# A change to a kernel

A Trainium2 kernel in raw Bass. Each change is traced through the code before it is run; then its result is given, and at the end why.

## The inputs

From the reference program:

~~~python
D_MODEL = 1024
BATCH = 1
SEQ = 1024
DEPTH = 2
DEC_BATCH = 8
DEC_SEQ = 1
PAST_LEN = 8192
PAGE_SIZE = 128
D_MIX = D_MODEL
S5_WIDTH = D_MIX // 4
S5_GROUP = 16
S5_GROUPS = S5_WIDTH // S5_GROUP
S5_STATE = 64
S5_DT_MIN = 1e-3
S5_DT_MAX = 1e-1
MLA_HEADS = 8
MLA_NOPE = 64
MLA_ROPE = 32
MLA_V = 64
MLA_WIDTH = MLA_HEADS * MLA_V
MLA_Q_LORA = D_MODEL // 4
MLA_KV_LORA = D_MODEL // 8
MLA_SCALE = (MLA_NOPE + MLA_ROPE) ** -0.5
ROPE_THETA = 10000.0
GLA_HEADS = 4
GLA_WIDTH = D_MIX - S5_WIDTH - MLA_WIDTH
GLA_DV = GLA_WIDTH // GLA_HEADS
GLA_DK = GLA_DV // 2
GLA_GATE_RANK = 16
GLA_GATE_NORM = 16.0
GLA_CHUNK = 64
D_FF = 11 * D_MODEL // 4
CONV_W = 3
QBLOCK = 128
RMS_EPS = 1e-6
NEG_INF = -1e30
IN_SPLITS = (S5_WIDTH, MLA_Q_LORA, MLA_KV_LORA, MLA_ROPE, GLA_HEADS * GLA_DK, GLA_HEADS * GLA_DK, GLA_WIDTH, GLA_GATE_RANK, GLA_WIDTH)
D_IN = sum(IN_SPLITS)
kernel_name = 'hymba_style_s5_mla_gla_convglu_step'
~~~

The reference program's inputs, by name, type and shape:

~~~text
x_prompt: float32 [1, 1024, 1024]
x_sample: float32 [8, 1, 1024]
cache_mla_ckv: float32 [2, 640, 128, 128]
cache_mla_krope: float32 [2, 640, 128, 32]
page_table: int32 [8, 64]
state_s5: float32 [2, 8, 16, 64, 2]
state_gla: float32 [2, 8, 4, 32, 64]
state_ffn_conv: float32 [2, 8, 2, 2816]
norm_mix_g: float32 [2, 1024]
w_in: float32 [2, 1024, 1456]
s5_a_re: float32 [2, 16, 64]
s5_a_im: float32 [2, 16, 64]
s5_log_dt: float32 [2, 16]
s5_b_re: float32 [2, 16, 64, 16]
s5_b_im: float32 [2, 16, 64, 16]
s5_c_re: float32 [2, 16, 16, 64]
s5_c_im: float32 [2, 16, 16, 64]
s5_d: float32 [2, 256]
s5_w_glu: float32 [2, 256, 256]
s5_b_glu: float32 [2, 256]
mla_q_norm_g: float32 [2, 256]
mla_w_qb: float32 [2, 256, 768]
mla_kv_norm_g: float32 [2, 128]
mla_w_uk: float32 [2, 128, 8, 64]
mla_w_uv: float32 [2, 128, 8, 64]
gla_w_gate: float32 [2, 16, 128]
gla_b_gate: float32 [2, 128]
gla_norm_g: float32 [2, 256]
w_out: float32 [2, 1024, 1024]
norm_ffn_g: float32 [2, 1024]
w_ffn_in: float32 [2, 1024, 5632]
ffn_conv_w: float32 [2, 3, 2816]
ffn_conv_b: float32 [2, 2816]
w_ffn_out: float32 [2, 2816, 1024]
norm_final_g: float32 [1024]
~~~

## The kernel

This version passes the check below. Parts that the changes do not touch are left out, as marked.

~~~python
import math
import concourse.bass as bass
from concourse import mybir
F32 = mybir.dt.float32
F32R = mybir.dt.float32r
I32 = mybir.dt.int32
U32 = mybir.dt.uint32
ALU = mybir.AluOpType
ACT = mybir.ActivationFunctionType
AX = mybir.AxisListType.X
P = 128
D_MODEL = 1024
SEQ = 1024
DEPTH = 2
SAMPLES = 8
PAST_LEN = 8192
PAGE = 128
TOKENS = SEQ + SAMPLES
# ... lines 19 to 25 left out
HEADS, NOPE, ROPE, V_DIM, LATENT, Q_LORA = 8, 64, 32, 64, 128, 256
# ... lines 27 to 33 left out
QT = SEQ // P
# ... lines 35 to 53 left out
    def __init__(self, eng, sem, base=0):
        self.eng, self.sem, self.base, self.n = eng, sem, base, 0
    def link(self, ins):
        self.n += 1
        ins.then_inc(self.sem, 1)
        self.eng.wait_ge(self.sem, self.base + self.n)
V_MIX, V_FFN, V_FIN, V_CW, V_CB, V_D, V_BGLU, V_QN, V_KVN, V_BG, V_GN = 0, 8, 16, 24, 90, 112, 114, 116, 118, 119, 120
def n3(t):
    return t.rearrange("p (n j) -> p n j", n=NSPLIT)
class Trunk:
    def __init__(self, nc, I, O, scratch):
        self.nc, self.I, self.O, self.scratch = nc, I, O, scratch
# ... lines 66 to 70 left out
        self.big = sb("big", [P, FT * TOKENS])
# ... lines 72 to 92 left out
        self.rstd = sb("rstd", [P, TOKENS])
# ... lines 94 to 99 left out
        self.small = sb("small", [P, 64])
        self.wg = sb("wg", [GLA_RANK, P])
        self.ps = nc.alloc_psum_tensor("ps", [P, 8, 512], F32)
    def sb(self, name, shape, dt=F32):
        return self.nc.alloc_sbuf_tensor(name, shape, dt)
    def sem(self, name):
        s = self.nc.alloc_semaphore(name)
        self.sems.append(s)
        return s
# ... lines 109 to 115 left out
    def T(self, i, n=1):
        return self.big[:, i * TOKENS:(i + n) * TOKENS]
    def W(self, a, n):
        return self.wring[:, a:a + n]
    def V(self, c, n=1):
        return self.vec[:, c:c + n]
    def psn(self, b):
        return self.ps[:, b:b + NSPLIT, 0:NCOL]
    def product(self, pe, bank, pairs, ready=None):
        last = None
        for k, (lhsT, rhs) in enumerate(pairs):
            if ready:
                ready(k)
            for n in range(NSPLIT):
                last = pe.matmul(self.ps[0:lhsT.shape[1], bank + n, 0:NCOL], lhsT, rhs[:, n * NCOL:(n + 1) * NCOL],
                                 start=(k == 0), stop=(k == len(pairs) - 1))
        return last
    def split_product(self, pe, bank, terms, ready=None):
        last = None
# ... lines 135 to 146 left out
    def setup(self):
        nc, I, ps, xT, hc, big, vec, cst, idx_f = self.nc, self.I, self.ps, self.xT, self.hc, self.big, self.vec, self.cst, self.idx_f
        ident = self.C("ident", P)
# ... lines 150 to 165 left out
        with nc.Block() as block:
# ... lines 167 to 199 left out
            def _(act):
                def squares(half, k):
# ... lines 202 to 204 left out
                    act.activation((self.rstd[:, :] if k == 0 else square[k % 2])[:, cols], xT[:, k, cols], ACT.Square).then_inc(z_sq, 1)
# ... lines 206 to 222 left out
            def _(dve):
# ... lines 224 to 239 left out
                def add(half, k):
# ... lines 241 to 244 left out
                    dve.tensor_tensor(self.rstd[:, cols], self.rstd[:, cols], square[k % 2][:, cols], ALU.add).then_inc(z_sum, 1)
# ... lines 246 to 254 left out
    def project(self):
        nc, ps, xT, hc, rstd, wring, s5par = self.nc, self.ps, self.xT, self.hc, self.rstd, self.wring, self.s5par
        L, T, V, C = self.of_layer, self.T, self.V, self.C
# ... lines 258 to 269 left out
        a_mm = self.sem("a_mm")
        a_ev = self.sem("a_ev")
        a_s5in = self.sem("a_s5in")
        a_s5z = self.sem("a_s5z")
# ... lines 274 to 279 stand in the diff
                 (4, [(C_GV, P, 0)]), (5, [(C_GV + P, P, 0)]), (6, [(C_GR, P, 0)]), (7, [(C_GR + P, P, 0)]),
                 (8, [(C_GLOW, GLA_RANK, 0)])]
        cols = [sum(n for _, n, _ in parts) for _, parts in tiles]
# ... lines 283 to 291 left out
        w_in = L("w_in").rearrange("(k p) n -> p k n", p=P)
        ones, ident = C("ones"), C("ident", P)
# ... lines 294 to 299 left out
        big = self.big
# ... lines 301 to 308 left out
        Z, G = self.Z, self.G
        b256 = lambda a: a.unsqueeze(2).to_broadcast([P, S5_GROUPS, S5_CH])
        sg, nsg = C("sign"), C("nsign")
        with nc.Block() as block:
            @block.gpsimd
            def _(pool):
# ... lines 315 to 317 left out
                for name, src in par_in.items():
                    for half in range(2):
                        pool.dma_start(par(name)[half * 64:half * 64 + 64, :], src).then_inc(a_s5in, 16)
                        n += 1
                pool.dma_start(par("DT"), L("s5_log_dt").partition_broadcast(P)).then_inc(a_s5in, 16)
                b_re, b_im = (L(x).rearrange("g p c -> p g c") for x in ("s5_b_re", "s5_b_im"))
                for half, (x, y) in enumerate(((b_re, b_im), (b_im, b_re))):
                    pool.dma_start(B[half * 64:half * 64 + 64], x).then_inc(a_s5in, 16)
                    pool.dma_start(Bsw[half * 64:half * 64 + 64], y).then_inc(a_s5in, 16)
                c_re, c_im = (L(x).rearrange("g c p -> (g c) p") for x in ("s5_c_re", "s5_c_im"))
                for m in range(2):
                    for o, (x, y) in enumerate(((c_re, c_im), (c_im, c_re))):
                        pool.dma_start(craw[:, o, m, 0:64], x[m * P:(m + 1) * P]).then_inc(a_s5in, 16)
                        pool.dma_start(craw[:, o, m, 64:128], y[m * P:(m + 1) * P]).then_inc(a_s5in, 16)
                for dst, name, k in ((V_FFN, "norm_ffn_g", KT), (V_D, "s5_d", 2), (V_BGLU, "s5_b_glu", 2),
                                     (V_QN, "mla_q_norm_g", 2), (V_KVN, "mla_kv_norm_g", 1), (V_BG, "gla_b_gate", 1),
                                     (V_GN, "gla_norm_g", 2), (V_CB, "ffn_conv_b", FT)):
# ... lines 335 to 340 stand in the diff
                sp.dma_start(V(V_MIX, KT), L("norm_mix_g").rearrange("(k p) -> p k", p=P)).then_inc(a_vec, 16)
                sp.dma_start(self.wg[:, :], L("gla_w_gate")).then_inc(a_gate, 16)
                for m, (_, parts) in enumerate(tiles):
# ... lines 344 to 348 left out
                    for src, n, at in parts:
                        sp.dma_start(slot(m, "raw")[:, :, at:at + n], w_in[:, :, src:src + n]).then_inc(a_w[home[m]], 16)
                sp.wait_ge(a_gate, 16)
            @block.tensor
            def _(pe):
                for m, (dst, parts) in enumerate(tiles):
# ... lines 355 to 357 left out
                    if m >= 2:
                        pe.wait_ge(a_ev, m - 1)
                    for k in range(KT):
                        if m == 0 and k == 2:
                            pe.wait_ge(a_sq, 1)
# ... lines 363 to 375 stand in the diff
                                last = pe.transpose(ps[:, 6 + o, j * P:(j + 1) * P], craw[:, o, j, :], ident)
                        last.then_inc(a_ct, 1)
            @block.scalar
            def _(act):
                def high_weights(m):
                    act.wait_ge(a_w[home[m]], 16 * sum(len(tiles[j][1]) for j in range(m + 1) if home[j] == home[m]))
                    act.activation(slot(m, "H"), slot(m, "raw"), ACT.Copy).then_inc(a_wh, 1)
                act.activation(T(0), xT[:, KT - 1, :], ACT.Square).then_inc(a_sq, 1)
                act.wait_ge(a_vec, 16)
                def high(k):
                    act.activation(self.inH[:, k, :], xT[:, k, :], ACT.Copy, scale=V(V_MIX + k)).then_inc(a_h, 1)
# ... lines 387 to 391 left out
                high_weights(1)
                act.wait_ge(a_stat, 1)
                act.activation(n3(rstd[:, :]), self.psn(3), ACT.Ln, scale=1.0 / D_MODEL, bias=self.small[:, 20:21]).then_inc(a_var, 1)
                act.wait_ge(a_var, 1)
                act.activation(rstd[:, :], rstd[:, :], ACT.Exp, scale=-0.5).then_inc(a_rs, 1)
                def functions(n):
                    act.wait_ge(a_s5z, n)
                    if n == 1:
                        act.activation(par("dt"), par("DT"), ACT.Exp).then_inc(a_s5e, 1)
                    elif n == 2:
                        act.activation(par("er"), par("x"), ACT.Exp).then_inc(a_s5e, 1)
# ... lines 403 to 413 stand in the diff
                s = Steps(dve, a_dve)
                TT, TS, STT = dve.tensor_tensor, dve.tensor_scalar, dve.scalar_tensor_tensor
                def low_weights(m):
                    dve.wait_ge(a_wh, m + 1)
                    TT(slot(m, "L"), slot(m, "raw"), slot(m, "H"), ALU.subtract).then_inc(a_wl, 1)
                def low(k):
                    dve.wait_ge(a_h, k + 1)
# ... lines 421 to 426 stand in the diff
                    dve.sem_inc(a_s5z, 1)
                def angles():
# ... lines 429 to 437 left out
                    for j, cc in enumerate((c1, c2, 2 * math.pi - c1 - c2)):
                        s.link(STT(par("r"), par("kf"), -cc, par(prev), ALU.mult, ALU.add))
# ... lines 440 to 502 left out
                def outputs(t):
# ... lines 504 to 508 left out
                    src = (self.ck, Bsw) if t == 0 else (G[:, :, t - 1, :], zsw[t % 2])
# ... lines 510 to 525 left out
                for m in range(len(tiles)):
                    drain(m)
# ... lines 528 to 538 left out
                    elif m < 6:
# ... lines 540 to 546 left out
                    elif m < 9:
                        outputs(3 * m - 17)
                        low_weights(m + 2)
# ... lines 550 to 555 stand in the diff
        vt = self.big[:, 18 * TOKENS:18 * TOKENS + 9 * 256].rearrange("p (t c) -> p t c", t=9)
        klt = self.big[:, 18 * TOKENS + 9 * 256:18 * TOKENS + 9 * 256 + SEQ].rearrange("p (t c) -> p t c", t=QT)
        return self.T(13), self.T(14), self.T(15), self.T(16), self.T(17), vt, klt
    def s5_gla(self):
        nc, ps, hc, big = self.nc, self.ps, self.hc, self.big
        L, T, V, C, W, par = self.of_layer, self.T, self.V, self.C, self.W, self.par
        ident, half_swap = C("ident", P), C("half_swap")
# ... lines 563 to 621 left out
        Z, G = self.Z, self.G
# ... lines 623 to 655 left out
        S = [take(256) for _ in range(RING)]
# ... lines 657 to 668 left out
        with nc.Block() as block:
            @block.sync
            def _(sp):
                sp.dma_start(wglu, L("s5_w_glu").rearrange("(k p) c -> p k c", p=P)).then_inc(b_in, 16)
                sp.dma_start(hraw, L("state_s5").rearrange("b g p r -> (b g) (p r)")).then_inc(b_in, 16)
# ... lines 674 to 678 left out
                for s in range(S5_STEP):
                    src = su[:, s * P:(s + 1) * P].rearrange("(g c) k -> c g k", g=16)
                    sp.dma_start(X[16 * s:16 * s + 16, :, SAMPLES:YW], src).then_inc(b_x, 16)
# ... lines 682 to 685 left out
                for t in range(S5_STEP):
                    dst = sy[:, t, :].rearrange("(g c) k -> c g k", g=16)
                    sp.dma_start(dst, Y[16 * t:16 * t + 16, :, :]).then_inc(b_yd, 16)
# ... lines 689 to 693 left out
                sp.dma_start(s0, L("state_gla").rearrange("b h d v -> (h d) b v")).then_inc(c_in, 16)
# ... lines 695 to 697 left out
                sp.dma_start(L("new_s5_sample").rearrange("b g p r -> (b g) (p r)"), hrow[:, 0, :]).then_inc(b_out, 16)
                sp.dma_start(L("new_s5_prompt").rearrange("b g p r -> (b g) (p r)"), hrow[0:16, 1, :]).then_inc(b_out, 16)
# ... lines 700 to 703 left out
                sp.dma_start(L("new_gla_sample").rearrange("b h d v -> (h d) b v"), s0).then_inc(c_out, 16)
                sp.wait_ge(c_st, 2 * NB + 1)
                for h in range(GLA_HEADS):
                    sp.dma_start(L("new_gla_prompt")[0, h], S[2 * NB % RING][32 * h:32 * h + 32, 64 * h:64 * h + 64]).then_inc(c_out, 16)
# ... lines 708 to 719 left out
            def _(pe):
# ... lines 721 to 729 left out
                for t in range(S5_STEP):
                    if t == 6:
                        pe.wait_ge(b_ke, 2)
                    bank = (5, 6, 7, 1)[t // 2]
# ... lines 734 to 743 left out
                self.product(pe, 5, [(self.wg[:, :], T(8)[0:GLA_RANK, :])]).then_inc(b_z, 1)
# ... lines 745 to 782 left out
                pe.transpose(ps[0:16, 6, P:2 * P], h1[:, 0:16], ident).then_inc(b_ht, 1)
# ... lines 784 to 839 left out
                def gate_product(m):
# ... lines 841 to 844 left out
                    self.product(pe, GLU_BANK[m], pairs).then_inc(b_g, 1)
# ... lines 846 to 867 left out
            def _(act):
# ... lines 869 to 887 left out
                act.activation(n3(gate), self.psn(5), ACT.Identity, bias=V(V_BG)).then_inc(b_gz, 1)
# ... lines 889 to 897 left out
                act.activation(soft, soft, ACT.Exp, scale=-1.0).then_inc(b_ga, 1)
                act.wait_ge(b_ga, 2)
                act.activation(soft, soft, ACT.Ln, bias=1.0).then_inc(b_ga, 1)
# ... lines 901 to 917 left out
                act.activation(E, b, ACT.Exp).then_inc(b_ga, 1)
                act.wait_ge(b_pre, 2)
                act.activation(kl, kl, ACT.Exp).then_inc(b_ga, 1)
                act.activation(ke, b, ACT.Exp, scale=-1.0).then_inc(b_ga, 1)
# ... lines 922 to 928 left out
                def sigmoid(m):
                    act.wait_ge(b_g, m + 1)
                    act.activation(n3(sgm[:, m, :]), self.psn(GLU_BANK[m]), ACT.Sigmoid, bias=V(V_BGLU + m)).then_inc(b_sg, 1)
                for n in range(NB + 1):
# ... lines 933 to 937 left out
                    act.activation(sq[0:w], ps[0:w, 6 + n % 2, 0:256], ACT.Square, scale=GLA_DV ** -0.5).then_inc(c_oc, 1)
# ... lines 939 to 952 left out
            def _(dve):
                s = Steps(dve, b_dve)
                STT, TT = dve.scalar_tensor_tensor, dve.tensor_tensor
# ... lines 956 to 1016 left out
                STT(qe, T(2), GLA_DK ** -0.5, E, ALU.mult, ALU.mult).then_inc(b_pre, 1)
# ... lines 1018 to 1022 left out
                TS = dve.tensor_scalar
# ... lines 1024 to 1036 left out
                def residual(m):
# ... lines 1038 to 1041 left out
                    STT(yT[:, m, SEQ:TOKENS], T(m)[:, SEQ:TOKENS], V(V_D + m), yT[:, m, SEQ:TOKENS], ALU.mult, ALU.add).then_inc(b_du, 1)
# ... lines 1043 to 1100 left out
                finish(NB)
    def mla_prompt(self):
        nc, ps, hc, rstd, big = self.nc, self.ps, self.hc, self.rstd, self.big
# ... lines 1104 to 1115 stand in the diff
        d_kp = self.sem("d_kp")
        d_out = self.sem("d_out")
        e_w = [self.sem(f"e_w{i}") for i in range(2)]
# ... lines 1119 to 1155 left out
        self.qs = qs = W(1024, 64).rearrange("p (b h) -> p b h", b=8)
        self.qr = qr = W(1088, 64).rearrange("p (b h) -> p b h", b=8)
        self.ckv_s, self.kpe_s, self.ct_s = W(1184, 8), self.wring[0:ROPE, 1192:1200], self.wring[0:8, 1200:1328]
# ... lines 1159 to 1165 stand in the diff
        KQ = NOPE + ROPE
        PAIRS = HEADS // 2
        NV = 2 * QT
        order = [(z, q) for j in range(4) for z in range(2) for q in (QT - 1 - j, j)]
# ... lines 1170 to 1176 left out
        step_at = {v: j for j, v in enumerate((0, 1, 2, 4, 5, 6, 8, 9, 10, 12))}
# ... lines 1178 to 1188 left out
        def drained(eng, k):
            eng.wait_ge({"A": e_xa, "D": e_xd, "V": e_oe}[kinds[k]], kinds[:k + 1].count(kinds[k]))
# ... lines 1191 to 1204 left out
        with nc.Block() as block:
            @block.sync
            def _(sp):
                for i in range(2):
                    sp.dma_start(T(2 + i), self.I["rope"][i]).then_inc(d_tab, 16)
                def weights(p):
# ... lines 1211 to 1213 left out
                    for k in range(2):
# ... lines 1215 to 1217 left out
                        sp.dma_start(heads(wqr[w][:, k, 0:64]), pair[:, :, NOPE:KQ]).then_inc(e_w[w], 16)
                        swapped = heads(wqr[w][:, k, 64:128])
                        sp.dma_start(swapped[:, :, 0:16], pair[:, :, NOPE + 16:KQ]).then_inc(e_w[w], 16)
# ... lines 1221 to 1239 stand in the diff
                pool.wait_ge(d_kp, 4)
                pool.tensor_copy(self.idx_i[:, :, :], self.idx_f[:, :, :]).then_inc(e_idx, 1)
# ... lines 1242 to 1246 left out
                for i in range(4):
                    at = bass.IndirectOffsetOnAxis(self.idx_i[:, LAPS, i:i + 1].bitcast(U32), 0)
# ... lines 1249 to 1278 stand in the diff
                    if j == 0:
                        pe.wait_ge(e_w[w], W_LOADS * (p // 2 + 1))
                        last = pe.transpose(ps[:, bank, 0:P], wuk[w], ident)
                    elif j in (1, 2, 3):
                        for kk in range(2):
                            last = pe.matmul(ps[:, bank, 0:NCOL], wqn[w][:, kk, :], T(9 + kk)[:, chunk(j - 1)], start=(kk == 0), stop=(kk == 1))
                    elif j in (4, 5, 6):
                        for kk in range(2):
                            last = pe.matmul(ps[:, bank, 0:NCOL], wqr[w][:, kk, :], T(9 + kk)[:, chunk(j - 4)], start=(kk == 0), stop=(kk == 1))
                    elif j in (7, 8):
                        x = T(11)[:, kchunk(j - 7)]
                        last = pe.matmul(ps[:, bank, 0:x.shape[1]], wuk[w], x, start=True, stop=True)
                    else:
                        drained(pe, step_of[p, 0])
                        drained(pe, step_of[p, 3])
                        for z in range(2):
                            last = pe.matmul(ps[:, bank, z * SAMPLES:(z + 1) * SAMPLES], wukT[0:64, z, :], query[w][z][0:NOPE, SEQ:TOKENS],
                                             start=True, stop=True)
                    last.then_inc(e_ax, 1)
                def scores(u):
                    p, z, q = units[u]
# ... lines 1300 to 1306 stand in the diff
                        pe.wait_ge(e_p, u - 1)
                    n = (q + 1) * P
# ... lines 1309 to 1323 left out
                def values(i):
# ... lines 1325 to 1327 left out
                    for w in range(2):
                        pe.transpose(ps[:, VALUES_BANK, (2 * w + 1) * P:(2 * w + 2) * P], rden[i % 2][:, w * P:(w + 1) * P], ident)
                    for at in (first_bank[4 * i + 4] - 1, first_bank[4 * i + 2], first_bank[4 * i + 3] - 1):
                        copied(pe, at)
                    for w, q in ((1, QT - 1 - j), (0, j)):
                        for kb in range(q + 1):
                            for z in range(2):
                                h = 2 * p + z
# ... lines 1336 to 1345 stand in the diff
                drained(pe, 9)
                pe.wait_ge(e_wv, 16)
                for t in range(QT):
# ... lines 1349 to 1351 left out
                pe.wait_ge(e_va, QT // 2)
                pe.wait_ge(e_vd, QT // 2)
                for u in range(NU):
# ... lines 1355 to 1359 left out
                        step(p + 1, step_at[v])
                    if v % 4 == 3:
# ... lines 1362 to 1387 stand in the diff
                    act.wait_ge(e_ax, NS * p + j + 1)
                    for z in range(2):
                        to = query[w][z][0:NOPE, chunk(j - 1)] if j < 4 else keys[w][z][0:NOPE, kchunk(j - 7)]
                        last = act.activation(to, ps[64 * z:64 * z + 64, bank, 0:to.shape[1]], ACT.Copy)
                    last.then_inc(e_xa, 1)
# ... lines 1393 to 1412 left out
                def factors(i):
                    act.wait_ge(e_o, i + 1)
                    if i:
# ... lines 1416 to 1430 stand in the diff
                        factors(u // 4 - 1)
                    copies(u)
                    if u + 2 < NU:
                        exponentials(u + 2)
                    if v in step_at and p + 1 < PAIRS and STEPS[step_at[v]] == "A":
                        drain(p + 1, step_at[v])
                factors(NU // 4 - 1)
            @block.vector
            def _(dve):
                TT, TS, STT = dve.tensor_tensor, dve.tensor_scalar, dve.scalar_tensor_tensor
# ... lines 1441 to 1454 stand in the diff
                    dve.wait_ge(e_ax, NS * p + j + 1)
                    if j == 0:
                        dve.tensor_copy(wukT[0:64, 0, :], ps[0:64, bank, 0:P])
                        dve.tensor_copy(wukT[0:64, 1, :], ps[64:128, bank, 0:P]).then_inc(e_xd, 1)
                    elif j < 7:
                        cols = chunk(j - 4)
                        TT(cosq[:, cols], ps[0:64, bank, 0:NCOL], T(2)[0:64, cols], ALU.mult)
                        last = s.link(TT(sinq[:, cols], ps[64:128, bank, 0:NCOL], T(3)[64:128, cols], ALU.mult))
                        dve.sem_inc(e_xd, 1)
                        if j == 6 and p == 0:
                            for z in range(2):
                                rotated(0, z)
                            rotated_samples(0)
                    else:
                        for z in range(2):
                            h = 2 * p + z
                            last = dve.tensor_copy(qs[:, :, h:h + 1], ps[:, bank, z * SAMPLES:(z + 1) * SAMPLES].unsqueeze(2))
                        last.then_inc(e_xd, 1)
# ... lines 1473 to 1505 left out
                def output(i):
# ... lines 1507 to 1509 left out
                    TT(blocks[:, j:QT - j:QT - 1 - 2 * j, :], ps[:, VALUES_BANK, :].rearrange("p (w x c) -> p w x c", w=2, x=2)[:, :, 0, :],
                       rT.rearrange("p (w c) -> p w c", w=2), ALU.mult).then_inc(e_oe, 1)
                for j in (0, 4, 5, 6, 9):
                    drain(0, j)
                for u in range(3):
                    maxima(u)
# ... lines 1516 to 1522 stand in the diff
                        copies(u)
                    if u and u % 4 == 0:
# ... lines 1525 to 1529 left out
                    if v in step_at and p + 1 < PAIRS and STEPS[step_at[v]] == "D":
                        drain(p + 1, step_at[v])
# ... lines 1532 to 1536 left out
    def mla_sample(self):
        nc, ps, hc, big = self.nc, self.ps, self.hc, self.big
        L, T, V, C, W = self.of_layer, self.T, self.V, self.C, self.W
        ident = C("ident", P)
# ... lines 1541 to 1567 left out
        KB = [self.first_keys + [None] * 4, [None] * SAMPLES]
# ... lines 1569 to 1626 left out
        with nc.Block() as block:
            @block.sync
            def _(sp):
                sp.dma_start(wuv, L("mla_w_uv").rearrange("l h n -> l (h n)")).then_inc(f_wuv, 16)
# ... lines 1631 to 1657 left out
            def _(pe):
                def flip(kind, x, k):
# ... lines 1660 to 1662 left out
                    if kind == "prob":
                        pe.wait_ge(f_p, x + 1)
                        tiles = [prob[:, j * P:(j + 1) * P] for j in range(8)]
                    elif kind == "rot":
                        pe.wait_ge(f_rl, x + 1)
                        tiles = [rord[:, j * P:(j + 1) * P] for j in range(8)]
                    else:
                        slot, z, lap = place(x // 2)
                        pe.wait_ge(f_k[slot][z], 64 * lap + 64)
                        tiles = [KB[slot][4 * z + 2 * k + i][:, (4 * (x % 2) + j) * P:(4 * (x % 2) + j + 1) * P]
# ... lines 1673 to 1710 left out
                pe.matmul(x, W(1088, 64)[0:ROPE], self.kpe_s, start=False, stop=True).then_inc(f_self, 1)
# ... lines 1712 to 1801 left out
            def _(dve):
                TT, TS, STT = dve.tensor_tensor, dve.tensor_scalar, dve.scalar_tensor_tensor
# ... lines 1804 to 1841 left out
                def update(g):
# ... lines 1843 to 1846 left out
                    STT(acc[z], acc[z], alpha[z], ps[:, V_BANK[z], 0:P], ALU.mult, ALU.add).then_inc(f_oc, 1)
# ... lines 1848 to 1880 left out
    def out_and_ffn(self):
        nc, ps, xT, hc, rstd = self.nc, self.ps, self.xT, self.hc, self.rstd
        L, V, C, vec = self.of_layer, self.V, self.C, self.vec
        ident, ones = C("ident", P), C("ones")
# ... lines 1885 to 1959 left out
        with nc.Block() as block:
            @block.sync
            def _(sp):
# ... lines 1963 to 1970 left out
                sp.dma_start(craw, L("state_ffn_conv").rearrange("b i f -> (b i) f")).then_inc(g_in, 16)
# ... lines 1972 to 1985 left out
                sp.dma_start(L("new_conv_sample")[:, 0, :], L("state_ffn_conv")[:, 1, :]).then_inc(g_out, 16)
                sp.wait_ge(g_te, TT_BANKS)
                sp.dma_start(L("new_conv_prompt").rearrange("b i f -> (b i) f"), crow[0:2]).then_inc(g_out, 16)
                sp.dma_start(L("new_conv_sample")[:, 1, :], crow[2:10]).then_inc(g_out, 16)
# ... lines 1990 to 1997 left out
            def _(pe):
# ... lines 1999 to 2022 left out
                def stream_ready(k):
                    if k == 0:
                        pe.wait_ge(o_ev, KT - 1)
                    if k == KT - 1:
# ... lines 2027 to 2029 left out
                        self.product(pe, 0, [(ones, rstd[:, :]), (ones, normed)]).then_inc(g_st, 1)
# ... lines 2031 to 2069 left out
            def _(act):
                def squares(m):
# ... lines 2072 to 2074 left out
                    act.activation(rstd[:, :] if m == 0 else hc[:, 2 + m % 2, :], xT[:, m, :], ACT.Square).then_inc(o_sq, 1)
# ... lines 2076 to 2083 left out
                def stream_high(k):
                    act.activation(sH[:, k, :], xT[:, k, :], ACT.Copy, scale=V(V_FFN + k)).then_inc(g_h, 1)
# ... lines 2086 to 2109 left out
                act.activation(normed, xT[:, KT - 1, :], ACT.Square).then_inc(g_sq, 1)
                act.wait_ge(g_st, 1)
                act.activation(n3(rstd[:, :]), self.psn(0), ACT.Ln, scale=1.0 / D_MODEL, bias=self.small[:, 20:21]).then_inc(g_vc, 1)
                act.wait_ge(g_vc, 1)
                act.activation(rstd[:, :], rstd[:, :], ACT.Exp, scale=-0.5).then_inc(g_rs, 1)
# ... lines 2115 to 2140 left out
                def down_squares(i, parity):
                    if last_pair(i):
                        for n in range(KT - 1):
# ... lines 2144 to 2146 left out
                            act.activation(rstd[:, :] if n == 0 else g[n % 2][:, 2:], xT[:, n, :], ACT.Square).then_inc(g_sq, 1)
                pipeline(act, up, down_squares)
            @block.vector
            def _(dve):
                TT, TS, STT = dve.tensor_tensor, dve.tensor_scalar, dve.scalar_tensor_tensor
# ... lines 2152 to 2154 left out
                def stream_low(k):
                    dve.wait_ge(g_h, k + 1)
                    STT(sL[:, k, :], xT[:, k, :], V(V_FFN + k), sH[:, k, :], ALU.mult, ALU.subtract).then_inc(g_hl, 1)
# ... lines 2158 to 2160 left out
                def add_square(m):
# ... lines 2162 to 2164 left out
                    TT(rstd[:, :], rstd[:, :], hc[:, 2 + m % 2, :], ALU.add).then_inc(o_sum, 1)
# ... lines 2166 to 2172 left out
                for m in range(KT):
# ... lines 2174 to 2176 left out
                    TT(n3(xT[:, m, :]), n3(xT[:, m, :]), self.psn(out_bank(m)), ALU.add).then_inc(o_ev, 1)
# ... lines 2178 to 2191 left out
                def up(i, parity):
                    for t in range(2):
# ... lines 2194 to 2198 left out
                        TT(n3(g[t][:, 2:]), self.psn(3), n3(rstd[:, :]), ALU.mult).then_inc(g_gc, 1)
# ... lines 2200 to 2207 left out
                        STT(cs, cbuf[:, bass.ds(f, 1), :, 0], w[0], cs, ALU.mult, ALU.add).then_inc(g_conv, 1)
# ... lines 2209 to 2215 left out
                        TT(n3(c), self.psn(0), n3(c), ALU.mult).then_inc(g_vc, 1)
# ... lines 2217 to 2226 left out
                def add(n):
# ... lines 2228 to 2230 left out
                    TT(rstd[:, :], rstd[:, :], g[n % 2][:, 2:], ALU.add).then_inc(g_sum, 1)
# ... lines 2232 to 2240 left out
    def final(self):
        nc, ps, xT, hc, big, rstd = self.nc, self.ps, self.xT, self.hc, self.big, self.rstd
        C, V = self.C, self.V
        ident, ones = C("ident", P), C("ones")
# ... lines 2245 to 2248 left out
        HALF = D_MODEL // 2
# ... lines 2250 to 2252 left out
        tiles = [(t, P if t < QT else SAMPLES) for t in range(QT + 1)]
        RING = 3
        order = {}
        with nc.Block() as block:
# ... lines 2257 to 2284 left out
            def _(act):
# ... lines 2286 to 2294 left out
                for t, w in tiles:
                    act.wait_ge(h_tr, order[t, 0])
                    dst = y[:, t, 0:HALF] if t < QT else ysm[:, 0:HALF]
                    act.activation(dst, ps[0:w, t % RING, :], ACT.Copy, scale=root[0:w, t:t + 1]).then_inc(h_ea, 1)
            @block.vector
            def _(dve):
# ... lines 2301 to 2310 left out
                for t, w in tiles:
                    dve.wait_ge(h_tr, order[t, 1])
                    dst = y[:, t, HALF:] if t < QT else ysm[:, HALF:]
# ... lines 2314 to 2376 left out
    I = {n: nc.dram_tensor(f"in_{n}", a.shape, mybir.dt.from_np(a.dtype), kind="ExternalInput").ap() for n, a in arrays.items()}
# ... lines 2378 to 2385 left out
~~~

## The check

Each version is built for the chip and then run in the instruction-level simulator with its race detector on. The run must end, and the outputs must be finite and agree with the reference within bounds. A version can fail by a data race, a semaphore race, a deadlock, NaN or inf, wrong values, a read of memory that it has not written, or a refusal by the build. The simulator fills memory that was never written with NaN and refuses most reads of bytes that still belong to an earlier tile.

## Change 1, to the kernel above

~~~diff
--- before.py
+++ after.py
@@ -274,6 +274,13 @@
         a_s5e = self.sem("a_s5e")
         a_ct = self.sem("a_ct")
         a_dve = self.sem("a_dve")
+        a_qs = self.sem("a_qs")
+        a_qa = self.sem("a_qa")
+        a_cs = self.sem("a_cs")
+        a_nm = self.sem("a_nm")
+        a_ln = self.sem("a_ln")
+        a_nr = self.sem("a_nr")
+        a_norm = self.sem("a_norm")
         tiles = [(9, [(C_CQ, P, 0)]), (10, [(C_CQ + P, P, 0)]), (11, [(C_CKV, P, 0)]),
                  (12, [(C_KPE, ROPE, q * ROPE) for q in range(4)]),
                  (0, [(C_U, P, 0)]), (1, [(C_U + P, P, 0)]), (2, [(C_GQ, P, 0)]), (3, [(C_GK, P, 0)]),
@@ -335,6 +342,8 @@
                     pool.dma_start(V(dst, k), L(name).rearrange("(k p) -> p k", p=P)).then_inc(a_s5in, 16)
                 for i in range(3):
                     pool.dma_start(V(V_CW + FT * i, FT), L("ffn_conv_w")[i].rearrange("(k p) -> p k", p=P)).then_inc(a_s5in, 16)
+                pool.wait_ge(a_qs, 2)
+                pool.tensor_tensor(T(2), T(2), T(3), ALU.add).then_inc(a_qa, 1)
             S5_IN = 16 * (5 + 4 + 8 + 8 + 3)
             @block.sync
             def _(sp):
@@ -363,13 +372,28 @@
                             self.product(pe, 3, [(ones, rstd[:, :]), (ones, T(0))]).then_inc(a_stat, 1)
                         if m == 0:
                             pe.wait_ge(a_l, k + 1)
+                        if m == 4 and k == 4:
+                            pe.wait_ge(a_ln, 2)
+                            for i, squares in enumerate((T(2), T(4))):
+                                last = pe.matmul(ps[:, 6, SAMPLES * i:SAMPLES * (i + 1)], ones, squares[:, SEQ:TOKENS], start=True, stop=True)
+                            last.then_inc(a_nm, 1)
                         wH, wL = slot(m, "H")[:, k, :], slot(m, "L")[:, k, :]
                         for i, (w, x) in enumerate(((wH, self.inH), (wL, self.inH), (wH, self.inL))):
                             for n in range(NSPLIT):
                                 last = pe.matmul(ps[0:cols[m], 3 * (m % 2) + n, 0:NCOL], w, x[:, k, n * NCOL:(n + 1) * NCOL],
                                                  start=(k == 0 and i == 0), stop=(k == KT - 1 and i == 2))
                     last.then_inc(a_mm, 1)
+                    if m in (2, 3):
+                        if m == 2:
+                            pe.wait_ge(a_qa, 1)
+                        else:
+                            pe.wait_ge(a_cs, 1)
+                            pe.wait_ge(a_ln, 1)
+                        for i in range(2):
+                            last = pe.matmul(ps[:, 6 + i, :], ones, T(2 if m == 2 else 4)[:, i * 512:(i + 1) * 512], start=True, stop=True)
+                        last.then_inc(a_nm, 1)
                     if m == 4:
+                        pe.wait_ge(a_ln, 4)
                         pe.wait_ge(a_s5in, S5_IN)
                         for o in range(2):
                             for j in range(2):
@@ -403,11 +427,33 @@
                     elif n == 3:
                         act.activation(par("s"), par("r"), ACT.Sin).then_inc(a_s5e, 1)
                         act.activation(par("c"), par("r2"), ACT.Sin).then_inc(a_s5e, 1)
+                eps = self.small[:, 20:21]
+                norms = ((T(3), Q_LORA, self.small[:, 21:22]), (T(4), LATENT, 0.0))
                 functions(1)
                 high_weights(2)
                 functions(2)
                 functions(3)
-                for m in range(3, len(tiles)):
+                high_weights(3)
+                act.wait_ge(a_ev, 2)
+                for i in range(2):
+                    act.activation(T(2 + i), T(9 + i), ACT.Square).then_inc(a_qs, 1)
+                high_weights(4)
+                act.wait_ge(a_ev, 3)
+                act.activation(T(4), T(11), ACT.Square).then_inc(a_cs, 1)
+                for i, (r, width, _) in enumerate(norms):
+                    act.wait_ge(a_nm, i + 1)
+                    if i == 0:
+                        act.wait_ge(a_qa, 1)
+                    act.activation(r[:, 0:SEQ], ps[:, 6:8, :].rearrange("p b n -> p (b n)"), ACT.Ln, scale=1.0 / width, bias=eps).then_inc(a_ln, 1)
+                    if i == 0:
+                        high_weights(5)
+                act.wait_ge(a_nm, 3)
+                for i, (r, width, _) in enumerate(norms):
+                    act.activation(r[:, SEQ:TOKENS], ps[:, 6, SAMPLES * i:SAMPLES * (i + 1)], ACT.Ln, scale=1.0 / width, bias=eps).then_inc(a_ln, 1)
+                act.wait_ge(a_ln, 4)
+                for r, _, bias in norms:
+                    act.activation(r, r, ACT.Exp, scale=-0.5, bias=bias).then_inc(a_nr, 1)
+                for m in range(6, len(tiles)):
                     high_weights(m)
             @block.vector
             def _(dve):
@@ -421,6 +467,8 @@
                     STT(self.inL[:, k, :], xT[:, k, :], V(V_MIX + k), self.inH[:, k, :], ALU.mult, ALU.subtract).then_inc(a_l, 1)
                 def drain(m):
                     dve.wait_ge(a_mm, m + 1)
+                    if m in (7, 8):
+                        dve.wait_ge(a_norm, m - 5)
                     TT(n3(T(tiles[m][0])[0:cols[m], :]), self.psn(3 * (m % 2))[0:cols[m]], n3(rstd[0:cols[m], :]), ALU.mult).then_inc(a_ev, 1)
                 def step_size():
                     dve.wait_ge(a_s5in, S5_IN)
@@ -550,6 +598,13 @@
                         if m < 8:
                             outputs(3 * m - 16)
                             outputs(3 * m - 15)
+                        if m == 6:
+                            dve.wait_ge(a_nr, 1)
+                            for i in range(2):
+                                STT(T(9 + i), T(9 + i), V(V_QN + i), T(3), ALU.mult, ALU.mult).then_inc(a_norm, 1)
+                        elif m == 7:
+                            dve.wait_ge(a_nr, 2)
+                            STT(T(11), T(11), V(V_KVN), T(4), ALU.mult, ALU.mult).then_inc(a_norm, 1)
                     elif m + 2 < len(tiles):
                         low_weights(m + 2)
     def gla_homes(self):
@@ -1104,12 +1159,10 @@
         L, T, V, C, W = self.of_layer, self.T, self.V, self.C, self.W
         ident, ones, swap, causal = C("ident", P), C("ones"), C("rope_swap"), C("causal")
         d_tab = self.sem("d_tab")
-        d_sq = self.sem("d_sq")
-        d_ss = self.sem("d_ss")
-        d_var = self.sem("d_var")
-        d_rs = self.sem("d_rs")
         e_q = self.sem("e_q")
         d_sw = self.sem("d_sw")
+        d_swd = self.sem("d_swd")
+        d_kout = self.sem("d_kout")
         d_n = self.sem("d_n")
         d_tr = self.sem("d_tr")
         d_tre = self.sem("d_tre")
@@ -1159,7 +1212,6 @@
         vt = big[:, 5 * TOKENS:5 * TOKENS + QT * 512].rearrange("p (t c) -> p t c", t=QT)
         ct = big[:, 16 * TOKENS:16 * TOKENS + 9 * P].rearrange("p (t c) -> p t c", t=9)
         kt = T(18)[:, 0:9 * ROPE].rearrange("p (t c) -> p t c", t=9)
-        r2 = T(19)
         keys = [[T(0), T(1)], [T(12), T(13)]]
         query = [[T(14), T(15)], [T(20), T(21)]]
         prob, pT = [T(16), T(17)], [small_pT, [T(18), T(19)]]
@@ -1221,19 +1273,21 @@
                         sp.dma_start(swapped[:, :, 16:32], pair[:, :, NOPE:NOPE + 16]).then_inc(e_w[w], 16)
                     sp.dma_start(wuk[w], w_uk[:, p * P:(p + 1) * P]).then_inc(e_w[w], 16)
                 weights(0)
+                sp.wait_ge(d_tre, 3)
+                sp.dma_start(L("new_ckv_prompt").rearrange("b g p c -> p (b g) c"), ct[:, 0:QT, :]).then_inc(d_out, 16)
+                sp.dma_start(L("new_ckv_sample").rearrange("b s c -> (b s) c"), ct[0:SAMPLES, QT, :]).then_inc(d_out, 16)
                 sp.dma_start(wuv, L("mla_w_uv").rearrange("l h n -> l (h n)")).then_inc(e_wv, 16)
                 weights(1)
                 sp.wait_ge(d_tre, 5)
-                sp.dma_start(L("new_ckv_prompt").rearrange("b g p c -> p (b g) c"), ct[:, 0:QT, :]).then_inc(d_out, 16)
-                sp.dma_start(L("new_ckv_sample").rearrange("b s c -> (b s) c"), ct[0:SAMPLES, QT, :]).then_inc(d_out, 16)
-                sp.dma_start(L("new_krope_prompt").rearrange("b g p c -> p (b g) c"), kt[:, 0:QT, :]).then_inc(d_out, 16)
-                sp.dma_start(L("new_krope_sample").rearrange("b s c -> (b s) c"), kt[0:SAMPLES, QT, :]).then_inc(d_out, 16)
+                sp.dma_start(L("new_krope_prompt").rearrange("b g p c -> p (b g) c"), kt[:, 0:QT, :]).then_inc(d_kout, 16)
+                sp.dma_start(L("new_krope_sample").rearrange("b s c -> (b s) c"), kt[0:SAMPLES, QT, :]).then_inc(d_kout, 16)
                 weights(2)
                 weights(3)
-                sp.wait_ge(d_out, 64)
+                sp.wait_ge(d_out, 32)
+                sp.wait_ge(d_kout, 32)
             @block.gpsimd
             def _(pool):
-                pool.wait_ge(d_n, 2)
+                pool.wait_ge(d_n, 1)
                 for pair in keys:
                     for k in pair:
                         pool.tensor_copy(k[NOPE:KQ, 0:SEQ], T(4)[NOPE:KQ, 0:SEQ]).then_inc(d_kp, 1)
@@ -1249,30 +1303,23 @@
                     pool.indirect_dma_start(self.first_keys[i], None, self.ckv_rows, at).then_inc(self.first_k, 16)
             @block.tensor
             def _(pe):
-                pe.wait_ge(d_sq, 1)
-                self.product(pe, 3, [(ones, T(15))]).then_inc(d_ss, 1)
-                pe.wait_ge(d_sq, 3)
-                self.product(pe, 0, [(ones, T(13)), (ones, T(14))]).then_inc(d_ss, 1)
-                pe.wait_ge(d_var, 2)
-                self.product(pe, 0, [(swap, T(12))]).then_inc(d_sw, 1)
-                pe.wait_ge(d_n, 1)
+                self.product(pe, 5, [(swap, T(12))]).then_inc(d_sw, 1)
                 for q in range(2):
                     for j in range(4):
                         t = 4 * q + j
                         last = pe.transpose(ps[:, 3 + q, j * P:(j + 1) * P], T(11)[:, t * P:(t + 1) * P], ident)
                     last.then_inc(d_tr, 1)
-                pe.transpose(ps[0:8, 5, 0:P], T(11)[:, SEQ:TOKENS], ident).then_inc(d_tr, 1)
-                pe.wait_ge(d_n, 2)
-                for t in range(QT):
-                    last = pe.transpose(ps[:, 6, t * ROPE:(t + 1) * ROPE], T(4)[0:ROPE, t * P:(t + 1) * P], ident[0:ROPE, 0:ROPE])
-                last.then_inc(d_tr, 1)
-                pe.transpose(ps[0:8, 7, 0:ROPE], T(4)[0:ROPE, SEQ:TOKENS], ident[0:ROPE, 0:ROPE]).then_inc(d_tr, 1)
+                pe.transpose(ps[0:8, 1, 0:P], T(11)[:, SEQ:TOKENS], ident).then_inc(d_tr, 1)
                 def step(p, j):
                     k, w = step_of[p, j], p % 2
                     if p == 0:
                         bank = 2 + k % 6
                         if k >= 6:
                             drained(pe, k - 6)
+                        elif k in (1, 2):
+                            pe.wait_ge(d_tre, k)
+                        elif k == 3:
+                            pe.wait_ge(d_swd, 1)
                     else:
                         bank = 7
                         drained(pe, k - 1)
@@ -1300,7 +1347,13 @@
                     if u % NV == 0:
                         pe.wait_ge(e_q, 2 * p + 2)
                         drained(pe, step_of[p, 8])
-                        pe.wait_ge(d_kp, 4)
+                        if p:
+                            pe.wait_ge(d_kp, 4)
+                    if u == 0:
+                        pe.wait_ge(d_kp, 1)
+                        pe.wait_ge(d_tre, 5)
+                    if u == 2:
+                        pe.wait_ge(d_kp, 2)
                     if u % 2 == 0 and u >= 4:
                         pe.wait_ge(e_p, u - 3)
                     if u % 2 == 1 and u >= 2:
@@ -1336,10 +1389,13 @@
                                 last = pe.matmul(ps[64 * z:64 * z + 64, VALUES_BANK, 2 * w * P:(2 * w + 1) * P], vt[:, kb, h * V_DIM:(h + 1) * V_DIM],
                                                  pT[w][z][:, kb * P:(kb + 1) * P], start=(kb == 0), stop=(kb == q))
                     last.then_inc(e_o, 1)
-                pe.wait_ge(d_tre, 5)
-                pe.wait_ge(d_n, 4)
                 for j in range(NS):
                     step(0, j)
+                    if j == 6:
+                        pe.wait_ge(d_n, 1)
+                        for t in range(QT):
+                            pe.transpose(ps[:, 0, t * ROPE:(t + 1) * ROPE], T(4)[0:ROPE, t * P:(t + 1) * P], ident[0:ROPE, 0:ROPE])
+                        pe.transpose(ps[0:8, 0, 256:256 + ROPE], T(4)[0:ROPE, SEQ:TOKENS], ident[0:ROPE, 0:ROPE]).then_inc(d_tr, 1)
                 drained(pe, 2)
                 for u in range(3):
                     scores(u)
@@ -1362,26 +1418,13 @@
                         values(u // 4)
             @block.scalar
             def _(act):
-                for dst, src in ((15, 11), (13, 9), (14, 10)):
-                    act.activation(T(dst), T(src), ACT.Square).then_inc(d_sq, 1)
-                for i, (r, bank, width) in enumerate(((r2, 3, LATENT), (rstd[:, :], 0, Q_LORA))):
-                    act.wait_ge(d_ss, i + 1)
-                    act.activation(n3(r), self.psn(bank), ACT.Ln, scale=1.0 / width, bias=self.small[:, 20:21]).then_inc(d_var, 1)
-                for i, r in enumerate((r2, rstd[:, :])):
-                    act.wait_ge(d_var, i + 1)
-                    act.activation(r, r, ACT.Exp, scale=-0.5, bias=self.small[:, 21:22] if i else 0.0).then_inc(d_rs, 1)
                 for q in range(2):
                     act.wait_ge(d_tr, q + 1)
                     act.activation(ct[:, 4 * q:4 * q + 4, :].rearrange("p t c -> p (t c)"), ps[:, 3 + q, :], ACT.Copy).then_inc(d_tre, 1)
                 act.wait_ge(d_tr, 3)
-                act.activation(ct[0:8, QT, :], ps[0:8, 5, 0:P], ACT.Copy).then_inc(d_tre, 1)
-                act.activation(self.ct_s, ps[0:8, 5, 0:P], ACT.Copy)
-                act.wait_ge(d_tr, 4)
-                act.activation(kt[:, 0:QT, :].rearrange("p t c -> p (t c)"), ps[:, 6, 0:QT * ROPE], ACT.Copy).then_inc(d_tre, 1)
-                act.wait_ge(d_tr, 5)
-                act.activation(kt[0:8, QT, :], ps[0:8, 7, 0:ROPE], ACT.Copy).then_inc(d_tre, 1)
+                act.activation(self.ct_s, ps[0:8, 1, 0:P], ACT.Copy)
+                act.activation(ct[0:8, QT, :], ps[0:8, 1, 0:P], ACT.Copy).then_inc(d_tre, 1)
                 act.activation(self.ckv_s, T(11)[:, SEQ:TOKENS], ACT.Copy)
-                act.activation(self.kpe_s, T(4)[0:ROPE, SEQ:TOKENS], ACT.Copy)
                 def drain(p, j):
                     k, w = step_of[p, j], p % 2
                     bank = 2 + k % 6 if p == 0 else VALUES_BANK
@@ -1416,15 +1459,22 @@
                         act.wait_ge(e_oe, i)
                     act.activation(rT.rearrange("p (w c) -> p w c", w=2),
                                    ps[:, VALUES_BANK, :].rearrange("p (w x c) -> p w x c", w=2, x=2)[:, :, 1, :], ACT.Copy).then_inc(e_rt, 1)
-                for j in (1, 2, 3, 7, 8):
+                for j in (1, 2, 3):
                     drain(0, j)
-                act.wait_ge(d_out, 64)
+                act.wait_ge(d_tr, 4)
+                act.activation(kt[:, 0:QT, :].rearrange("p t c -> p (t c)"), ps[:, 0, 0:QT * ROPE], ACT.Copy).then_inc(d_tre, 1)
+                act.activation(kt[0:8, QT, :], ps[0:8, 0, 256:256 + ROPE], ACT.Copy).then_inc(d_tre, 1)
+                for j in (7, 8):
+                    drain(0, j)
+                act.activation(self.kpe_s, T(4)[0:ROPE, SEQ:TOKENS], ACT.Copy)
+                act.wait_ge(d_out, 32)
                 exponentials(0)
                 for t in range(0, QT, 2):
                     act.wait_ge(e_vm, t + 1)
                     act.activation(vt[:, t, :], ps[:, 5, :], ACT.Copy).then_inc(e_va, 1)
                     if t == 0:
                         exponentials(1)
+                act.wait_ge(d_kout, 32)
                 for u in range(NU):
                     p, v = u // NV, u % NV
                     if u and u % 4 == 0:
@@ -1441,14 +1491,10 @@
                 s = Steps(dve, e_dve)
                 dve.wait_ge(d_tab, 32)
                 s.link(TT(T(4), T(12), T(2), ALU.mult))
-                dve.wait_ge(d_rs, 1)
-                STT(T(11), T(11), V(V_KVN), r2, ALU.mult, ALU.mult).then_inc(d_n, 1)
                 dve.wait_ge(d_sw, 1)
-                s.link(TT(n3(T(12)), self.psn(0), n3(T(3)), ALU.mult))
+                TT(n3(T(12)), self.psn(5), n3(T(3)), ALU.mult).then_inc(d_swd, 1)
+                dve.wait_ge(d_swd, 1)
                 TT(T(4), T(4), T(12), ALU.add).then_inc(d_n, 1)
-                dve.wait_ge(d_rs, 2)
-                for m in range(2):
-                    STT(T(9 + m), T(9 + m), V(V_QN + m), rstd[:, :], ALU.mult, ALU.mult).then_inc(d_n, 1)
                 def drain(p, j):
                     k, w = step_of[p, j], p % 2
                     bank = 2 + k % 6 if p == 0 else VALUES_BANK
@@ -1516,7 +1562,7 @@
                 for t in range(1, QT, 2):
                     dve.wait_ge(e_vm, t + 1)
                     dve.tensor_copy(vt[:, t, :], ps[:, 6, :]).then_inc(e_vd, 1)
-                dve.wait_ge(d_out, 64)
+                dve.wait_ge(d_kout, 32)
                 for u in range(NU):
                     p, v = u // NV, u % NV
                     if u % 2 == 0:
~~~

### Trace

**Step 1. Inventory.**
- Project semaphores: a_qs, a_qa, a_cs, a_nm, a_ln, a_nr, a_norm added.
- Project gpsimd: waits a_qs 2, adds T(3) into T(2), raises a_qa.
- Project tensor: ones-products into banks 6 and 7 after m = 2 and m = 3; sample columns into bank 6 at m = 4, k = 4; the `craw` transposes wait a_ln 4.
- Project scalar: squares of T(9), T(10), T(11) into T(2), T(3), T(4); Ln and Exp into T(3), T(4); `high_weights` interleaved.
- Project vector: `drain(7)`, `drain(8)` wait a_norm; STT on T(9), T(10), T(11).
- mla_prompt semaphores: d_sq, d_ss, d_var, d_rs and `r2` go; d_swd and d_kout come.
- mla sync: latent output after d_tre 3, rope-key output after d_tre 5 on d_kout.
- mla gpsimd: waits d_n 1.
- mla tensor: swap into bank 5, T(11) transposes into 3, 4, 1, T(4) transposes into bank 0 after step 6; new waits in `step` and `scores`.
- mla scalar and vector: norm code removed, evacuations moved, waits split.

**Step 2. Can the project engines block one another?**
ScalarE runs `high_weights(3)`, then waits a_ev 2, met by `drain(1)`. Squares raise a_qs to 2; GpSimd raises a_qa. TensorE finishes m = 2 with `last.then_inc(a_mm, 1)` before `pe.wait_ge(a_qa, 1)`, so `drain(2)` can run and a_ev reaches 3. ScalarE then does `high_weights(4)` and squares T(11): a_cs = 1. TensorE's m = 2 norm product gives a_nm 1; ScalarE's first Ln gives a_ln 1.

TensorE's m = 3 wait for a_cs and a_ln 1 again follows the a_mm increment. `high_weights(5)` stands before the second Ln, and m = 4 at k = 4 waits a_ln 2. A load of tile 5 that waits for the product of m = 3 or earlier is free by then. The load's own waits are in lines left out. The second Ln gives 2, the sample products give a_nm 3, the two sample Ln give a_ln 4, and only then do Exp and `high_weights(6)` follow. TensorE after m = 4 waits a_ln 4, which needs nothing later from it. No cycle shows.

**Step 3. Are banks 6 and 7 reused too early?**
Main products use `3 * (m % 2)` plus 0 to 2, thus banks 0 to 5. The first norm product writes 6 and 7; the second waits a_ln 1, after the first Ln read them. The sample products wait a_ln 2. The transposes of `craw` wait a_ln 4. Each write follows the reader's increment, which the PSUM page of the Trainium skill requires between engines on one bank.

The two sample products both have start=True in bank 6, columns 0:8 and 8:16. The second clears bits, not data, and neither accumulates further, so columns 0:8 survive.

**Step 4. Are T(2), T(3), T(4) read and overwritten in order?**
GpSimd reads both squares after a_qs 2. Ln into T(3) waits a_qa 1. T(2) is still needed in columns SEQ:TOKENS for the m = 4 sample product; its next writer is `drain(6)`, which waits a_mm 7, later on TensorE's in-order matmuls. T(4): columns 0:1024 are overwritten by Ln after a_nm 2, the last 8 after a_nm 3. So all 1032 columns of T(3) and T(4) are written before `act.activation(r, r, ACT.Exp`, and a_ln 4 covers ScalarE's own read-after-write.

`drain(7)` writes T(3) and waits a_norm 2; the m = 6 loop raises it twice. `drain(8)` writes T(4) and waits a_norm 3, raised at m = 7. Both increments come earlier in the vector stream, so these self-waits end. Whether other S5 scratch uses T(2) to T(4) lies in omitted lines 301 to 308; nothing printed places it there.

**Step 5. Are the normalisations numerically the same?**
Widths 256 and 128, eps at small 20 and the query bias at small 21 match the removed code. V_QN and V_KVN are loaded under a_s5in, which vector awaits in `step_size`. T(9) in place: ScalarE's square awaited a_ev, and the STT awaits a_nr, so drain, square and rewrite are chained. The operands are legal: GpSimd touches SBUF only, and the PSUM reads are on ScalarE.

**Step 6. Early PSUM use in mla_prompt.**
The swap fills banks 5 to 7. With step_of[0, j] = j, as `drained(pe, 9)` and the order suggest, steps 0 to 5 use banks 2 to 7. Bank 3 waits d_tre 1, bank 4 d_tre 2, and bank 5 d_swd 1, which also covers 6 and 7. From k = 6 `drained(pe, k - 6)` applies.

Bank 1 holds the sample transpose. Its two ScalarE readers are `ct_s` and then the increment that makes d_tre 3. Bank 0 gets eight 32-column blocks and 256:288. Scores start with `pe.wait_ge(d_tre, 5)`, past all of those readers.

**Step 7. Does the new order of ScalarE hang?**
ScalarE drains 1, 2, 3, then waits d_tr 4. TensorE needs d_n 1 and step 6 for that, where step 6 needs only `drain(0, 0)` on vector for bank 2. Vector's rope chain waits d_tab and d_sw, both early. Steps 7 and 8 need drains 1 and 2, already issued. The queue on sync gets d_tre 3 without any weights, and d_tre 5 with `weights(0)` only. Both latent DMAs make d_out 32, both rope-key DMAs d_kout 32. These counts agree.

**Step 8. Output buffers and keys.**
`ct` spans T(16) and part of T(17), the `prob` tiles. `exponentials(0)` comes after d_out 32. `kt` is in T(18), a `pT` tile; both ScalarE and vector wait d_kout 32 before the main loop that copies into it.

GpSimd after d_n 1 writes T(12) partitions 64:96. Vector's last read of T(12) is the add that raises d_n, and TensorE's swap ended before d_sw. Keys arrive as T(0), T(1), T(12), T(13). Units 0 and 1 have z = 0 and wait d_kp 1; unit 2 starts z = 1 with d_kp 2; later pairs wait 4.

**Step 9. The vector rope chain and late T(4) readers.**
The linked product reads T(12) before `TT(n3(T(12)), self.psn(5)`; then `dve.wait_ge(d_swd, 1)` guards the add. Since d_swd has one producer and value 1, no other increment can meet it. `kpe_s` is now copied from T(4) after drains 7 and 8; ScalarE's d_tr 4 implies d_n 1. No printed line writes T(4) later, though the homes of `cosq` and `sinq` are left out. GpSimd reads T(4) freely beside those drains too.

**Step 10. Weighing.**
No printed line fails. The riskiest new access is the reuse of T(3) and T(4) as norm rows, closed by `dve.wait_ge(a_norm, m - 5)`. The next is bank 0 under the scores, closed by `pe.wait_ge(d_tre, 5)`. What remains is unseen scratch placement. The forecast is a pass.

Verdict before the run: it passes the check (chance of passing: 77 in 100).

### Result

The version passed the check. It also gave the right result on a Trainium2 chip.

## Why change 1 passed

A near version failed with a data race:

~~~text
RaceCondition: Single-core race (core 0)
WRITE(big) without proper synchronization with prior op READ(big) which is DVE instruction #233, but this WRITE is only synchronized with DVE instructions through #231.
Prior Instruction I-1986 : DVE TensorScalarPtr out=[dt.float32@big_set+10320:[[22704, 128], [1, 1032]]] in=[dt.float32@big_set+10320:[[22704, 128], [1, 1032]], dt.float32@vec_set+117:[[160, 128], [1, 1]], dt.float32@big_set+3096:[[22704, 128], [1, 1032]]] op0=AluOpType.mult reverse0=False op1=AluOpType.mult reverse1=False apply_transpose=False is_tensor_scalar_addr=False is_scalar_tensor_tensor=True is_tensor_tensor_scan=False negate_second_output=False  update:S[a_norm]++1
[cut]
~~~

From that version to this one:

~~~diff
--- before.py
+++ after.py
@@ -468,4 +468,6 @@
                 def drain(m):
                     dve.wait_ge(a_mm, m + 1)
+                    if m in (7, 8):
+                        dve.wait_ge(a_norm, m - 5)
                     TT(n3(T(tiles[m][0])[0:cols[m], :]), self.psn(3 * (m % 2))[0:cols[m]], n3(rstd[0:cols[m], :]), ALU.mult).then_inc(a_ev, 1)
                 def step_size():
~~~

The fragile place is the reuse of T(3) and T(4) as norm rows. In `project`, ScalarE leaves the scale rows there: `norms = ((T(3), Q_LORA, ...), (T(4), LATENT, 0.0))`. Vector reads them in `STT(T(9 + i), T(9 + i), V(V_QN + i), T(3), ...)` during trip m = 6, and in the T(11) product during trip m = 7. The very next drains overwrite them, since tile 7 goes to T(3) and tile 8 to T(4).

The line that keeps this right is `dve.wait_ge(a_norm, m - 5)`. `drain(7)` waits for 2, the two increments of trip 6; `drain(8)` waits for 3, the increment of trip 7. All come earlier in the Vector stream, so the waits end.

The near version lacks exactly this wait. Its message names the prior read: output at 10320 = 10 × 1032, T(10), with an input at 3096 = 3 × 1032, T(3), updating a_norm. The unsynchronised write is not printed. The lines that differ touch only `drain(7)` and `drain(8)`, and of these only `drain(7)` writes a tile that this read names, T(3). So the write is `drain(7)`, ordered only through Vector instruction #231 while the read is #233.

The rule follows from the message and the diff: for the race detector, Vector queue order alone does not order a write after an earlier Vector read. The Vector page of the Trainium skill measures stale read-after-write on that engine; it gives no measurement for this write-after-read case.

The trace in hindsight. The forecast was right. Step 4 decided it: it placed `drain(7)` on T(3) and `drain(8)` on T(4), and counted a_norm 2 and 3 correctly; step 10 named that wait as the closing line.

Step 2 rested on left-out load waits, step 4 on unseen S5 scratch, step 6 on `step_of[0, j] = j`, and step 9 on the unseen homes of `cosq` and `sinq`. The pass shows that the checker met no race or hang from these; the lines themselves stay unseen. The chip run gave the right result, which is separate evidence from the simulator's pass.

To carry over. When a change parks temporary rows in tiles that a later drain on the same Vector queue overwrites, check that the drain waits on a semaphore raised by the last Vector read of those rows, and count its increments.
